# A change to a kernel

A Trainium2 kernel in raw Bass. Each change is traced through the code before it is run; then its result is given, and at the end why.

## The inputs

From the reference program:

~~~python
D_MODEL = 1024
BATCH = 1
SEQ = 256
DEPTH = 2
CTX_LEN = 256
GRID_W = 64
NORM_EPS = 1e-6
N_BRANCHES = 3
GLA_HEADS = 4
GLA_DK = D_MODEL // (2 * GLA_HEADS)
GLA_DV = D_MODEL // GLA_HEADS
GLA_QK = GLA_HEADS * GLA_DK
GLA_V = GLA_HEADS * GLA_DV
GLA_RANK = 16
GLA_TEMP = 16.0
GLA_CHUNK = 64
HEAD_DIM = 128
ATT_Q_HEADS = D_MODEL // HEAD_DIM
ATT_KV_HEADS = ATT_Q_HEADS // 4
ATT_GROUP = ATT_Q_HEADS // ATT_KV_HEADS
ATT_Q = ATT_Q_HEADS * HEAD_DIM
ATT_KV = ATT_KV_HEADS * HEAD_DIM
ROPE_THETA = 10000.0
Q_BLOCK = 128
LRU_WIDTH = D_MODEL
LRU_BLOCKS = 8
LRU_BW = LRU_WIDTH // LRU_BLOCKS
LRU_C = 8.0
LRU_CONV = 4
LRU_CONV_LEFT = 2
D_FF = 2816
FFN_CONV = 3
FFN_CONV_LEFT = 1
IN_SPLITS = (GLA_QK, GLA_QK, GLA_V, GLA_V, GLA_RANK, GLA_RANK,
             ATT_Q, ATT_KV, ATT_KV, LRU_WIDTH, LRU_WIDTH, N_BRANCHES * D_MODEL)
D_IN = 2 * GLA_QK + 2 * GLA_V + 2 * GLA_RANK + ATT_Q + 2 * ATT_KV + 2 * LRU_WIDTH + N_BRANCHES * D_MODEL
~~~

The reference program's inputs, by name, type and shape:

~~~text
x: float32 [1, 256, 1024]
c: float32 [1, 1024]
ctx: float32 [1, 256, 1024]
c_ctx: float32 [1024]
w_ada: float32 [2, 1024, 6144]
b_ada: float32 [2, 6144]
norm_gains: float32 [2, 4, 1024]
w_in: float32 [2, 1024, 9760]
gla_w_decay: float32 [2, 2, 16, 512]
gla_b_decay: float32 [2, 2, 512]
gla_norm_g: float32 [2, 1024]
att_q_norm_g: float32 [2, 128]
att_k_norm_g: float32 [2, 128]
lru_conv_w: float32 [2, 4, 1024]
lru_conv_b: float32 [2, 1024]
lru_w_gates: float32 [2, 2, 2, 8, 128, 128]
lru_b_gates: float32 [2, 2, 2, 1024]
lru_lambda: float32 [2, 2, 1024]
w_branch: float32 [2, 3, 1024, 1024]
w_out: float32 [2, 1024, 1024]
ffn_w_up: float32 [2, 1024, 5632]
ffn_conv_w: float32 [2, 3, 5632]
ffn_conv_b: float32 [2, 5632]
ffn_w_down: float32 [2, 2816, 1024]
~~~

## The kernel

This version passes the check below. Parts that the changes do not touch are left out, as marked.

~~~python
from contextlib import ExitStack
import numpy as np
import concourse.bass as bass
from concourse import mybir
F32 = mybir.dt.float32
F32R = mybir.dt.float32r
I32 = mybir.dt.int32
ALU = mybir.AluOpType
ACT = mybir.ActivationFunctionType
AX_X = mybir.AxisListType.X
P = 128
D_MODEL, SEQ, CTX, DEPTH, GRID_W = 1024, 256, 256, 2, 64
TOK = CTX + SEQ
KT = D_MODEL // P
EPS = 1e-6
HEADS, DK, DV, RANK, TEMP, CHUNK = 4, 128, 256, 16, 16.0, 64
NCH = TOK // CHUNK
AQ, AKV, HD = 8, 2, 128
BLOCKS = 8
D_FF = 2816
FT = D_FF // P
UK, UC = 4, 256
RAW, HI, LEAD = 7, 3, 2
# ... lines 24 to 73 left out
class Chain:
    def __init__(self, eng, sem):
        self.eng, self.sem, self.k = eng, sem, 0
    def link(self, ins):
        ins.then_inc(self.sem, 1)
        self.k += 1
        self.eng.wait_ge(self.sem, self.k)
def build(nc, xt, cvec, weights, w_ada, w_gate, w_lr, w_dec, params, rope, out):
    with ExitStack() as ctx:
        def sb(name, shape, dt=F32):
            return ctx.enter_context(nc.sbuf_tensor(name, shape, dt))
        def sem(name):
            return ctx.enter_context(nc.semaphore(name))
        ident = sb("ident", [P, P])
        ones = sb("ones", [P, P])
        swap = sb("swap", [P, P])
        cs = sb("cs", [P, 2, SEQ])
# ... lines 91 to 104 left out
        one, eps = sb("one", [P, 1]), sb("eps", [P, 1])
# ... lines 106 to 112 left out
        ctx.enter_context(nc.sbuf_tensor("arena", [P, slots * TOK], F32, align_bytes=64))
        def at(name, slot, shape, dt=F32, extra=0):
            size = 4 * int(np.prod(shape[1:]))
            assert slot * SLOT + extra + size <= slots * SLOT, (name, slot, size, slots)
            return nc.alloc_sbuf_tensor_at(name, shape, dt, offset=base + slot * SLOT + extra)
        def tiles(name, slot, n, dt=F32):
            return at(name, slot, [P, n, TOK], dt)
        X, H, WR, WH, M = 0, 8, 24, 24 + 2 * RAW, 24 + 2 * RAW + 2 * HI
# ... lines 121 to 133 left out
        gqk = at("gqk", M, [P, HEADS, 2, TOK])
        gv = at("gv", M + 8, [P, TOK // P, HEADS * DV])
        av = at("av", M + 16, [P, TOK // P, AKV * HD])
        ak = tiles("ak", M + 18, AKV)
        aq = tiles("aq", M + 20, AQ)
        state = at("state", M + 25, [P, 2, NCH, DV])
        gl_ke, gl_c, gl_ki, gl_ep, gl_qd = (tiles(n, M + 33 + 2 * i, 2)
# ... lines 141 to 149 stand in the diff
        xc = tiles("xc", M + 36, BLOCKS)
# ... lines 151 to 156 stand in the diff
        l_ti, l_a, l_th = (tiles(n, M + 44 + 2 * i, 2) for i, n in enumerate(("l_ti", "l_a", "l_th")))
        wgate = at("wgate", M + 50, [P, 4, P])
        mh, ml = tiles("mh", M, KT, F32R), tiles("ml", M + 36, KT, F32R)
        sqm, nt = tiles("sqm", M + 20, KT), tiles("nt", M + 28, KT)
# ... lines 161 to 163 left out
        ps = ctx.enter_context(nc.psum_tensor("ps", [P, 8, 512], F32))
# ... lines 165 to 167 left out
        s_in, s_par = sem("x_loaded"), sem("params_loaded")
        s_const, s_ready = sem("pool_consts_made"), sem("vector_consts_made")
        raw_full = [sem(f"raw_full{i}") for i in range(RAW)]
        s_hi, s_lo, s_used = sem("w_hi_made"), sem("w_lo_made"), sem("w_unit_used")
        s_gate = sem("gate_weights_full")
        ada_full = [sem(f"ada_first_full{i}") for i in range(4)]
        s_round, s_rowc = sem("ada_rounds_done"), sem("ada_rows_copied")
        s_red, s_ada = sem("ada_columns_done"), sem("ada_columns_taken")
        taken = [sem("pair0_taken"), sem("pair1_taken")]
        s_csil, s_c32 = sem("cond_silu_made"), sem("padded_cond_made")
        s_mod = sem("mod_made")
        s_sq, s_stat, s_rstd = sem("squares_made"), sem("stat_done"), sem("rstd_made")
        s_nt, s_hhi, s_h = sem("scaled_made"), sem("h_hi_made"), sem("h_made")
        s_x = sem("x_updated")
        s_sp, s_c4 = sem("softplus_parts_made"), sem("softplus_made")
        s_lrw, s_wdec = sem("lr_weights_loaded"), sem("decay_weights_loaded")
        s_lrz, s_lrh, s_lrl = sem("lr_pad_zeroed"), sem("lr_hi_made"), sem("lr_lo_made")
        s_lrp, s_lr, s_amz = sem("lr_done"), sem("lr_copied"), sem("att_mask_zeroed")
        s_gz, s_ga, s_gl, s_gm = sem("decay_logits_done"), sem("abs_made"), sem("ln_made"), sem("min_made")
# ... lines 187 to 193 stand in the diff
        s_arstd, s_anorm, s_arot, s_arope = sem("att_rstd"), sem("att_normed"), sem("att_swapped"), sem("att_roped")
        s_sc, s_nb, s_ex = sem("scores_done"), sem("neg_max_made"), sem("probs_exped")
        s_pn, s_pt, s_ptc, s_av = sem("probs_normed"), sem("probs_transposed"), sem("probsT_copied"), sem("att_out_done")
        s_ahi, s_alo = sem("att_hi"), sem("att_lo")
        s_lz, s_ltz, s_lt, s_la2 = sem("lru_logits_done"), sem("lru_logits_taken"), sem("lru_exps_made"), sem("lru_squares")
        s_lv, s_ls, s_lh = sem("lru_v_made"), sem("lru_sqrt_made"), sem("lru_h_made")
        s_c_act, s_c_dve = sem("act_chain"), sem("dve_chain")
        s_out = sem("out_stored")
        block = ctx.enter_context(nc.Block())
        def pcol(l, name):
            a, b = PCOLS[name]
            return par[:, l, a:b]
# ... lines 206 to 217 left out
        def wait_pair_taken(eng, l, name, i):
            q = PAIR_AT[l, name, i]
            eng.wait_ge(taken[q % 2], q // 2 + 1)
        def wait_pair_used(eng, q):
            eng.wait_ge(s_used, PAIR_UNIT[q + 1])
        CHUNK_ORDER = [list(range(NCH)), [3, 2, 1, 0, 7, 6, 5, 4]]
        HSCALE = HD ** -0.5
# ... lines 225 to 230 stand in the diff
            ng = len(segs_of(c0_of(l)))
            return (0 if l == 0 else 16), [(h, g) for h in range(AQ) for g in range(2 - ng, 2)]
        @block.sync
        def _(sp_):
# ... lines 235 to 251 left out
            sp_.dma_start(out, x[:, :, CTX:TOK]).then_inc(s_out, 16)
# ... lines 253 to 256 left out
        def _(pool):
            pool.dma_start(par[:], params).then_inc(s_par, 16)
            pool.dma_start(cin[:], cvec).then_inc(s_par, 16)
            pool.dma_start(cs[:], rope).then_inc(s_par, 16)
            nc.gpsimd.memset(ident[:], 0.0).then_inc(s_const, 1)
            nc.gpsimd.memset(swap[:], 0.0).then_inc(s_const, 1)
            nc.gpsimd.memset(keep[:], 1.0).then_inc(s_const, 1)
            made = 3
            def select(v, op, fill, base, pattern, mult):
                nonlocal made
                pool.wait_ge(s_const, made)
                nc.gpsimd.affine_select(out=v, in_=v, compare_op=op, fill=fill, base=base, pattern=pattern,
                                        channel_multiplier=mult).then_inc(s_const, 1)
# ... lines 270 to 302 left out
        def _(act):
            chain = Chain(act, s_c_act)
            link = chain.link
# ... lines 306 to 327 left out
            def evac_first(q):
# ... lines 329 to 345 left out
                elif name == "lx":
                    for f in range(2):
                        t = 2 * i + f
                        ins = A_(xc[:, t], pair_[:, f], ACT.Identity, scale=pcol(l, "cw")[:, 2 * KT + t:2 * KT + t + 1],
                                 bias=pcol(l, "cb")[:, t:t + 1])
# ... lines 351 to 363 left out
                elif name == "up":
# ... lines 365 to 367 left out
                    for f in range(2):
                        t = 2 * i + f
                        ins = A_(fa[j][:, f, c0:], pair_[:, f, c0:], ACT.Identity,
                                 scale=pcol(l, "fw")[:, t + 2 * FT:t + 2 * FT + 1], bias=pcol(l, "fb")[:, t:t + 1])
# ... lines 372 to 390 left out
            def edge(u):
                q = UNIT[u][4] - 1 if u < NU and UNIT[u][3] == 0 else len(PAIR_UNIT) - 2 if u == NU else -1
                if q >= 0:
                    evac_first(q)
                if u + LEAD < NU:
                    hi(u + LEAD)
                if q >= 0:
                    evac_second(q)
# ... lines 399 to 420 left out
            for l in range(DEPTH):
# ... lines 422 to 432 left out
                A_(sp[:, 1], pcol(l, "lam"), ACT.Relu, scale=-1.0).then_inc(s_sp, 1)
# ... lines 434 to 444 left out
                def decay_logs(h):
# ... lines 446 to 452 left out
                    A_(gl_ke[:], gl_ke[:], ACT.Ln, bias=one[:]).then_inc(s_gl, 1)
                def decay_exps(h):
                    n = h + HEADS * l
                    act.wait_ge(s_gc, n + 1)
                    A_(gl_ke[:], gl_ke[:], ACT.Exp, scale=1.0 / TEMP).then_inc(s_ge, 1)
                    A_(gl_ki[:], gl_c[:], ACT.Exp, scale=-1.0 / TEMP).then_inc(s_ge, 1)
                    A_(gl_ep[:], gl_c[:], ACT.Exp, scale=1.0 / TEMP).then_inc(s_ge, 1)
# ... lines 460 to 474 stand in the diff
                edge(u0 + 2)
                act.wait_ge(s_lrp, l + 1)
                A_(lr[:], ps[0:2 * LRP, 7, :], ACT.Copy).then_inc(s_lr, 1)
# ... lines 478 to 480 left out
                decay_exps(0)
                edge(u0 + 5)
# ... lines 483 to 512 stand in the diff
                    act.wait_ge(s_nb, n0 + k + 1)
                    for t in range(2):
                        ins = A_(prob[b][:, t, 0:(g + 1) * CTX], ps[:, 4 + t, 0:(g + 1) * CTX], ACT.Exp,
                                 scale=HSCALE, bias=nb[:, b, t:t + 1], accum_out=sums[:, b, t:t + 1])
# ... lines 517 to 522 left out
                def out_hi(k):
                    h, g = items[k]
                    act.wait_ge(s_av, n0 + k + 1)
# ... lines 526 to 536 stand in the diff
                for h in range(AQ):
                    even, v = h % 2 == 0, ub + 9 * h // 6 + h % 2
                    first = (2 if l == 0 else 1) * h
                    for k in ((first, first + 1) if l == 0 else (first,)):
                        probT_copy(k)
                        if k + 1 < len(items):
                            exps(k + 1)
# ... lines 544 to 551 stand in the diff
                                edge(v)
                            if h + 2 < AQ:
                                tile_rstd(AKV + h + 2, 7)
# ... lines 555 to 560 stand in the diff
                    act.wait_ge(s_lh, b) if b else None
                    for d in range(2):
                        act.wait_ge(s_lz, 2 * b + d + 1)
# ... lines 564 to 575 left out
                def lru_sqrt(n):
                    act.wait_ge(s_lv, BLOCKS * l + n + 1)
                    A_(l_tr[:], l_tr[:], ACT.Sqrt, scale=-0.25).then_inc(s_ls, 1)
# ... lines 579 to 601 left out
        def _(dve):
            chain = Chain(dve, s_c_dve)
            link = chain.link
# ... lines 605 to 685 left out
            def edge(u):
                q = UNIT[u][4] - 1 if u < NU and UNIT[u][3] == 0 else len(PAIR_UNIT) - 2 if u == NU else -1
                if u + LEAD - 4 in ADA_RUN:
                    copy_rows(ADA_RUN[u + LEAD - 4])
                if q >= 0:
                    evac_first(q)
                if u + LEAD < NU:
                    lo(u + LEAD)
                if u + LEAD - 6 in ADA_RUN:
                    take_mod(ADA_RUN[u + LEAD - 6])
                if q >= 0:
                    evac_second(q)
# ... lines 698 to 735 left out
            for l in range(DEPTH):
# ... lines 737 to 794 left out
                def decayed_k(h):
                    n = h + HEADS * l
                    k = gqk[:, h, 1:2, :].broadcast_to([P, 2, TOK])
                    wait_pair_taken(dve, l, "gqk", h)
                    dve.wait_ge(s_ge, n * 3 + 1)
                    V.tensor_tensor(gl_ke[:], gl_ke[:], k, ALU.mult).then_inc(s_go, 1)
                    dve.wait_ge(s_ge, n * 3 + 2)
                    V.tensor_tensor(gl_ki[:, :, c0:], gl_ki[:, :, c0:], k[:, :, c0:], ALU.mult).then_inc(s_go, 1)
# ... lines 803 to 809 left out
                def mask_att(h):
# ... lines 811 to 817 left out
                    for d in range(2):
                        V.copy_predicated(attm[:, d].rearrange("p (t c) -> p t c", c=P)[:, v],
                                          KEEP[:, d:d + 1].broadcast_to([P, (TOK - c0) // P, P]),
                                          ps[:, 4 + d].rearrange("p (t c) -> p t c", c=P)[:, v]).then_inc(s_attm, 1)
                def states(h, e):
                    n = h + HEADS * l
                    dve.wait_ge(s_kv, n * 4 + e + 1)
                    dve.wait_ge(s_state, n * 4 + e) if e else None
                    last = min(2 * e + 1, NCH - 2)
                    for p in range(2 * e, last + 1):
                        for d in range(2):
                            c = CHUNK_ORDER[d][p]
                            kv_ = ps[:, 6 + c % 2, DV * d:DV * (d + 1)]
                            if p == 0:
                                ins = V.tensor_copy(state[:, d, 1], kv_)
                            else:
                                ins = V.scalar_tensor_tensor(state[:, d, p + 1], state[:, d, p], g_end[:, d, c:c + 1],
                                                             kv_, ALU.mult, ALU.add)
# ... lines 836 to 854 stand in the diff
                edge(u0 + 2)
                dve.wait_ge(s_lrp, l + 1)
                V.memset(attm[:], 0.0).then_inc(s_amz, 1)
# ... lines 858 to 864 left out
                for h in range(HEADS):
# ... lines 866 to 872 left out
                        decay_min(h + 1)
                    edge(u + 1)
# ... lines 875 to 903 stand in the diff
                    dve.wait_ge(s_sc, n0 + k + 1)
                    link(V.tensor_reduce(mx[:, b], ps[:, 4:6, 0:(g + 1) * CTX], AX_X, ALU.max))
                    V.tensor_scalar(nb[:, b], mx[:, b], -HSCALE, None, ALU.mult).then_inc(s_nb, 1)
                def normalise(k):
                    g, b = items[k][1], k % 2
                    dve.wait_ge(s_ex, n0 + k + 1)
                    link(V.reciprocal(rsum[:, b], sums[:, b]))
                    for t in range(2):
                        v = prob[b][:, t, 0:(g + 1) * CTX]
                        ins = V.tensor_scalar(v, v, rsum[:, b, t:t + 1], None, ALU.mult)
                    ins.then_inc(s_pn, 1)
                def out_lo(k):
                    h, g = items[k]
                    c = slice(g * CTX, (g + 1) * CTX)
                    dve.wait_ge(s_ahi, n0 + k + 1)
                    V.tensor_tensor(bl[:, h, c], ps[:, 6, 0:SEQ], bh[:, h, c].bitcast(F32), ALU.subtract).then_inc(s_alo, 1)
# ... lines 920 to 929 stand in the diff
                ub = ua + 2
                for h in range(AQ):
                    even, v = h % 2 == 0, ub + 9 * h // 6 + h % 2
                    first = (2 if l == 0 else 1) * h
# ... lines 934 to 943 stand in the diff
                                edge(v)
                            if h + 2 < AQ:
                                tile_norm(AKV + h + 2)
# ... lines 947 to 951 left out
                def lru_v(n):
                    b = BLOCKS * l + n
                    dve.wait_ge(s_la2, b + 1)
                    V.scalar_tensor_tensor(l_tr[:], l_tr[:], 1.0, l_th[:], ALU.add, ALU.mult).then_inc(s_lv, 1)
                    link(V.scalar_tensor_tensor(l_ti[:], l_ti[:], 1.0, xc[:, n, None].broadcast_to([P, 2, TOK]),
                                                ALU.add, ALU.mult))
                def lru_h(n):
# ... lines 959 to 967 left out
                    V.tensor_tensor(xc[:, n, c0:], l_h[:, 0, c0:], l_h[:, 1, c0:], ALU.add).then_inc(s_lh, 1)
# ... lines 969 to 992 left out
        def _(pe):
            mm = nc.tensor.matmul
# ... lines 995 to 1013 left out
            def ready(l, name, i, h):
# ... lines 1015 to 1020 left out
                elif name == "b1":
                    n0, items = att_items(l)
# ... lines 1023 to 1031 left out
            def part(u, k):
# ... lines 1033 to 1045 left out
                if name == "gv" or (name, i) == ("akv", 1):
                    rows = (k,) if k < 4 else (2 * k - 8, 2 * k - 7)
                    for r in rows:
                        for x_ in ((x_hi, x_lo) if k < 4 else (x_hi,)):
                            for kk in range(nk):
                                first = h == 0 and k < 4 and kk == 0 and x_ is x_hi and r % 2 == 0
                                ins = mm(dst[:, r // 2, 256 * (r % 2):256 * (r % 2 + 1)],
                                         x_[:, UK * h + kk, r * P:(r + 1) * P], w[:, kk, :], start=first,
                                         stop=h == m - 1 and k >= 4 and kk == nk - 1 and r % 2 == 1,
                                         skip_group_check=True)
# ... lines 1056 to 1071 left out
            def parts(u, a, b):
                for k in range(a, b):
                    part(u + k // 6, k % 6)
# ... lines 1075 to 1082 left out
            for l in range(DEPTH):
# ... lines 1084 to 1095 left out
                t_first = c0 // P
# ... lines 1097 to 1101 left out
                                 lr[d * LRP:d * LRP + RANK, :], start=True, stop=True)
                    ins.then_inc(s_gz, 1)
                def ke_transposes(h):
# ... lines 1105 to 1111 stand in the diff
                            ins = nc.tensor.transpose(ps[:, 6 + d, t * P:(t + 1) * P], gl_ke[:, d, t * P:(t + 1) * P],
                                                      ident[:])
                    ins.then_inc(s_keT, 1)
                def gla_att(h):
# ... lines 1116 to 1122 stand in the diff
                            ins = mm(ps[:, 4 + d, c], gl_ki[:, d, c], gl_qd[:, d, c], start=True, stop=True)
                    ins.then_inc(s_att, 1)
                def gla_kv(h, e):
                    n = h + HEADS * l
                    pe.wait_ge(s_keTc, n + 1)
                    pe.wait_ge(s_state, n * 4 + e) if e else None
# ... lines 1129 to 1134 left out
                    ins.then_inc(s_kv, 1)
                def gla_out(h):
                    n = h + HEADS * l
# ... lines 1138 to 1169 stand in the diff
                    for k in range(KT):
                        mm(ps[:, 7, :], lrh[:, k, :], x_[:, k, :], start=k == 0 and x_ is hh, stop=False)
# ... lines 1172 to 1178 left out
                decays(0)
                parts(u0 + 3, 0, 18)
# ... lines 1181 to 1192 stand in the diff
                        decays(h + 1)
                    if h == 0:
                        wait_pair_taken(pe, l, "gv", 0)
                    else:
                        wait_pair_taken(pe, l, "gv", h)
                    gla_kv(h, 0)
# ... lines 1199 to 1219 stand in the diff
                    pe.wait_ge(s_ex, n0 + k) if k else None
                    for t in range(2):
                        r0 = g * CTX + t * P
# ... lines 1223 to 1236 left out
                def att_out(k):
# ... lines 1238 to 1240 left out
                    for st in range(2 * g + 2):
                        ins = mm(ps[:, 6, 0:SEQ], av[:, st, kv * HD:(kv + 1) * HD], probT[b][:, st, :],
                                 start=st == 0, stop=st == 2 * g + 1)
                    ins.then_inc(s_av, 1)
# ... lines 1245 to 1260 stand in the diff
                for h in range(AQ):
                    b = 9 * h
                    if l == 0:
                        k = 2 * h
                        scores(k + 1)
                        pe.wait_ge(s_arope, min(AKV + h + 2, A_TILES))
# ... lines 1267 to 1274 left out
                        if h + 2 < AQ:
                            pe.wait_ge(s_aln, AKV + h + 2 + 1)
# ... lines 1277 to 1283 left out
                    else:
                        if h + 1 < AQ:
                            scores(h + 1)
                        pe.wait_ge(s_arope, A_TILES * l + min(AKV + h + 2, A_TILES))
# ... lines 1288 to 1293 left out
                        if h + 2 < AQ:
                            pe.wait_ge(s_aln, A_TILES * l + AKV + h + 2 + 1)
# ... lines 1296 to 1345 left out
def lay_out(inputs):
# ... lines 1347 to 1352 left out
    for l in range(DEPTH):
# ... lines 1354 to 1358 left out
        parts = {
            "gqk": units(w_in, [np.concatenate([tile(q0, h), tile(k0, h)]) for h in range(HEADS)]),
# ... lines 1361 to 1416 left out
~~~

## The check

Each version is built for the chip and then run in the instruction-level simulator with its race detector on. The run must end, and the outputs must be finite and agree with the reference within bounds. A version can fail by a data race, a semaphore race, a deadlock, NaN or inf, wrong values, a read of memory that it has not written, or a refusal by the build. The simulator fills memory that was never written with NaN and refuses most reads of bytes that still belong to an earlier tile.

## Change 1, to the kernel above

~~~diff
--- before.py
+++ after.py
@@ -141,9 +141,9 @@
                                             for i, n in enumerate(("gl_ke", "gl_c", "gl_ki", "gl_ep", "gl_qd")))
         keT = at("keT", M + 43, [P, 2, TOK // P, P])
         attm = tiles("attm", M + 45, 2)
-        go = at("go", M + 47, [P, TOK // P, DV])
+        go = tiles("go", M + 47, 2)
         lr = at("lr", M + 49, [2 * LRP, TOK])
-        gstat = at("gstat", M + 50, [P, 2, TOK // P])
+        gstat = tiles("gstat", M + 50, 1)
         prob = [tiles(f"prob{i}", M + 8 + 2 * i, 2) for i in range(2)]
         probT = [at(f"probT{i}", M + 12 + 2 * i, [P, TOK // P, SEQ]) for i in range(2)]
         bh, bl = tiles("bh", M + 20, KT, F32R), tiles("bl", M + 28, KT, F32R)
@@ -151,6 +151,8 @@
         asq = [tiles(f"asq{i}", M + 44 + i, 1) for i in range(2)]
         arot = [at(f"arot{i}", s_, [P, 2, SEQ]) for i, s_ in enumerate((M + 46, M + 49))]
         astat = [tiles(f"astat{i}", M + 47 + i, 1) for i in range(2)]
+        akst = [tiles(f"akst{i}", M + 35 + i, 1) for i in range(AKV)]
+        akrot = [at(f"akrot{i}", M + 33 + i, [P, 2, SEQ]) for i in range(AKV)]
         mixed = tiles("mixed", M + 8, KT)
         ev = tiles("ev", M + 16, 2)
         l_tr = tiles("l_tr", M + 18, 2)
@@ -187,7 +189,7 @@
         s_gc, s_ge, s_go, s_qd = sem("cum_made"), sem("decay_exps_made"), sem("decayed_k_made"), sem("decayed_q_made")
         s_keT, s_keTc, s_att, s_attm = sem("keT_done"), sem("keT_copied"), sem("gla_att_done"), sem("gla_att_masked")
         s_kv, s_state, s_o = sem("kv_done"), sem("states_made"), sem("gla_o_done")
-        s_ostat, s_oT, s_orstd, s_on = sem("o_rows_scaled"), sem("o_transposed"), sem("o_rstd"), sem("o_normed")
+        s_osq, s_ostat, s_orstd, s_on = sem("o_squares"), sem("o_stat"), sem("o_rstd"), sem("o_normed")
         s_prod, s_mix, s_evh, s_b = sem("product_made"), sem("mixed_made"), sem("split_hi_made"), sem("split_pairs_made")
         s_eva, s_fs = sem("centre_made"), sem("ffn_silu")
         s_asq, s_asd, s_aln = sem("att_squares"), sem("att_stat_done"), sem("att_ln_made")
@@ -225,6 +227,9 @@
         A_TILES = AQ + AKV
         def att_tile(t):
             return ak[:, t] if t < AKV else aq[:, t - AKV]
+        def att_bufs(l, t):
+            n = A_TILES * l + t
+            return (akst[t], akst[t], akrot[t]) if t < AKV else (asq[n % 2], astat[n % 2], arot[n % 2])
         def att_from(l, t):
             return 0 if t < AKV else c0_of(l)
         def att_items(l):
@@ -460,15 +465,31 @@
                 def keT_copy(h):
                     act.wait_ge(s_keT, h + HEADS * l + 1)
                     A_(keT[:].rearrange("p d t k -> p d (t k)"), ps[:, 6:8], ACT.Copy).then_inc(s_keTc, 1)
-                t_first = c0 // P
                 def out_squares(h):
                     act.wait_ge(s_o, h + HEADS * l + 1)
-                    for t in range(t_first, TOK // P):
-                        ins = A_(go[:, t], ps[:, 4 + t // 2, DV * (t % 2):DV * (t % 2 + 1)], ACT.Square,
-                                 accum_out=gstat[:, 0, t:t + 1])
-                    link(ins)
-                    link(A_(gstat[:, 1, t_first:], gstat[:, 0, t_first:], ACT.Ln, scale=1.0 / DV, bias=eps[:]))
-                    A_(gstat[:, 1, t_first:], gstat[:, 1, t_first:], ACT.Exp, scale=-0.5).then_inc(s_orstd, 1)
+                    A_(go[:, :, c0:], ps[:, 4:6, c0:], ACT.Square).then_inc(s_osq, 1)
+                def out_rstd(h):
+                    n = h + HEADS * l
+                    act.wait_ge(s_ostat, n + 1)
+                    act.wait_ge(s_on, n) if n else None
+                    link(A_(gstat[:, 0, c0:], ps[:, 6, c0:], ACT.Ln, scale=1.0 / DV, bias=eps[:]))
+                    A_(gstat[:, 0, c0:], gstat[:, 0, c0:], ACT.Exp, scale=-0.5).then_inc(s_orstd, 1)
+                def tile_square(t):
+                    n = A_TILES * l + t
+                    if t >= AKV:
+                        wait_pair_taken(act, l, "aq", (t - AKV) // 2)
+                    else:
+                        wait_pair_taken(act, l, "akv", 0)
+                    act.wait_ge(s_asd, n - 1) if n > 1 else None
+                    A_(att_bufs(l, t)[0][:, 0, att_from(l, t):], att_tile(t)[:, att_from(l, t):], ACT.Square).then_inc(s_asq, 1)
+                def tile_rstd(t, bank):
+                    n, c = A_TILES * l + t, att_from(l, t)
+                    act.wait_ge(s_asd, n + 1)
+                    act.wait_ge(s_anorm, n - 1) if n > 1 else None
+                    v = att_bufs(l, t)[1][:, 0, c:]
+                    A_(v, ps[:, bank, c:], ACT.Ln, scale=1.0 / HD, bias=eps[:]).then_inc(s_aln, 1)
+                    act.wait_ge(s_aln, n + 1)
+                    A_(v, v, ACT.Exp, scale=-0.5).then_inc(s_arstd, 1)
                 if l == 0:
                     edge(u0)
                 edge(u0 + 1)
@@ -483,30 +504,23 @@
                 for h in range(HEADS):
                     u = u0 + 6 + 4 * h
                     edge(u)
+                    if h:
+                        out_rstd(h - 1)
                     keT_copy(h)
                     edge(u + 1)
                     if h < HEADS - 1:
                         decay_logs(h + 1)
+                    else:
+                        tile_square(0)
+                        tile_square(1)
                     edge(u + 2)
                     if h < HEADS - 1:
                         decay_exps(h + 1)
+                    else:
+                        tile_rstd(0, 4)
+                        tile_rstd(1, 5)
                     edge(u + 3)
                     out_squares(h)
-                def tile_square(t):
-                    n = A_TILES * l + t
-                    if t >= AKV:
-                        wait_pair_taken(act, l, "aq", (t - AKV) // 2)
-                    else:
-                        wait_pair_taken(act, l, "akv", 0)
-                    act.wait_ge(s_asd, n - 1) if n > 1 else None
-                    A_(asq[n % 2][:, 0, att_from(l, t):], att_tile(t)[:, att_from(l, t):], ACT.Square).then_inc(s_asq, 1)
-                def tile_rstd(t, bank):
-                    n, c = A_TILES * l + t, att_from(l, t)
-                    act.wait_ge(s_asd, n + 1)
-                    act.wait_ge(s_anorm, n - 1) if n > 1 else None
-                    A_(astat[n % 2][:, 0, c:], ps[:, bank, c:], ACT.Ln, scale=1.0 / HD, bias=eps[:]).then_inc(s_aln, 1)
-                    act.wait_ge(s_aln, n + 1)
-                    A_(astat[n % 2][:, 0, c:], astat[n % 2][:, 0, c:], ACT.Exp, scale=-0.5).then_inc(s_arstd, 1)
                 n0, items = att_items(l)
                 def exps(k):
                     g, b = items[k][1], k % 2
@@ -526,11 +540,11 @@
                     A_(bh[:, h, g * CTX:(g + 1) * CTX], ps[:, 6, 0:SEQ], ACT.Copy).then_inc(s_ahi, 1)
                 ua = first_unit(l, "aq", 1)
                 edge(ua)
-                for t in range(4):
+                out_rstd(HEADS - 1)
+                for t in (2, 3):
                     tile_square(t)
-                    if t:
-                        tile_rstd(t - 1, 3 + t)
-                tile_rstd(3, 7)
+                for t in (2, 3):
+                    tile_rstd(t, 2 + t)
                 edge(ua + 1)
                 exps(0)
                 ub = ua + 2
@@ -544,8 +558,8 @@
                         if k == first:
                             if even:
                                 edge(v)
-                            if h + 2 < AQ:
-                                tile_square(AKV + h + 2)
+                            if h == 0:
+                                tile_square(AKV + 2)
                         out_hi(k)
                         if k == first:
                             if not even:
@@ -555,6 +569,8 @@
                         if k != first or l:
                             if even:
                                 edge(v + 1)
+                            if h + 3 < AQ:
+                                tile_square(AKV + h + 3)
                 act.wait_ge(s_c4, l + 1)
                 def lru_tanhs(n):
                     b = BLOCKS * l + n
@@ -836,19 +852,28 @@
                         if p < last:
                             link(ins)
                     ins.then_inc(s_state, 1)
-                t_first = c0 // P
-                def scale_rows(h):
+                def norm_out(h):
                     dve.wait_ge(s_orstd, h + HEADS * l + 1)
-                    for t in range(t_first, TOK // P):
-                        ins = V.tensor_scalar(go[:, t], ps[:, 4 + t // 2, DV * (t % 2):DV * (t % 2 + 1)],
-                                              gstat[:, 1, t:t + 1], None, ALU.mult)
-                    ins.then_inc(s_ostat, 1)
-                def norm_out(h):
-                    dve.wait_ge(s_oT, h + HEADS * l + 1)
-                    for v in range(2):
-                        ins = V.tensor_scalar(gqk[:, h, v, c0:], ps[:, 6 + v, c0:],
-                                              pcol(l, "g_gla")[:, h * 2 + v:h * 2 + v + 1], None, ALU.mult)
+                    for t in range(2):
+                        ins = V.scalar_tensor_tensor(gqk[:, h, t, c0:], ps[:, 4 + t, c0:],
+                                                     pcol(l, "g_gla")[:, h * 2 + t:h * 2 + t + 1], gstat[:, 0, c0:],
+                                                     ALU.mult, ALU.mult)
                     ins.then_inc(s_on, 1)
+                def tile_norm(t):
+                    n, v, c = A_TILES * l + t, att_tile(t), att_from(l, t)
+                    gq = pcol(l, "g_qk")
+                    col = AQ + t if t < AKV else t - AKV
+                    dve.wait_ge(s_arstd, n + 1)
+                    V.scalar_tensor_tensor(v[:, c:], v[:, c:], gq[:, col:col + 1], att_bufs(l, t)[1][:, 0, c:],
+                                           ALU.mult, ALU.mult).then_inc(s_anorm, 1)
+                def tile_rope(t, bank):
+                    n, v = A_TILES * l + t, att_tile(t)[:, CTX:]
+                    dve.wait_ge(s_anorm, n + 1)
+                    rot = att_bufs(l, t)[2]
+                    V.tensor_tensor(rot[:, 1], v, cs[:, 0], ALU.mult)
+                    dve.wait_ge(s_arot, n + 1)
+                    link(V.tensor_tensor(rot[:, 0], ps[:, bank, 0:SEQ], cs[:, 1], ALU.mult))
+                    V.tensor_tensor(v, rot[:, 0], rot[:, 1], ALU.add).then_inc(s_arope, 1)
                 if l == 0:
                     edge(u0)
                 edge(u0 + 1)
@@ -875,29 +900,20 @@
                     states(h, 1)
                     if h < HEADS - 1:
                         decay_sums(h + 1)
+                    edge(u + 2)
                     states(h, 2)
-                    edge(u + 2)
                     states(h, 3)
                     if h < HEADS - 1:
                         decayed_k(h + 1)
+                    else:
+                        tile_norm(0)
+                        tile_norm(1)
                     edge(u + 3)
+                    if h == HEADS - 1:
+                        tile_rope(0, 4)
+                        tile_rope(1, 5)
                     if h < HEADS - 1:
                         decayed_q(h + 1)
-                    scale_rows(h)
-                def tile_norm(t):
-                    n, v, c = A_TILES * l + t, att_tile(t), att_from(l, t)
-                    gq = pcol(l, "g_qk")
-                    col = AQ + t if t < AKV else t - AKV
-                    dve.wait_ge(s_arstd, n + 1)
-                    V.scalar_tensor_tensor(v[:, c:], v[:, c:], gq[:, col:col + 1], astat[n % 2][:, 0, c:],
-                                           ALU.mult, ALU.mult).then_inc(s_anorm, 1)
-                def tile_rope(t, bank):
-                    n, v = A_TILES * l + t, att_tile(t)[:, CTX:]
-                    dve.wait_ge(s_anorm, n + 1)
-                    V.tensor_tensor(arot[n % 2][:, 1], v, cs[:, 0], ALU.mult)
-                    dve.wait_ge(s_arot, n + 1)
-                    link(V.tensor_tensor(arot[n % 2][:, 0], ps[:, bank, 0:SEQ], cs[:, 1], ALU.mult))
-                    V.tensor_tensor(v, arot[n % 2][:, 0], arot[n % 2][:, 1], ALU.add).then_inc(s_arope, 1)
                 n0, items = att_items(l)
                 def row_max(k):
                     g, b = items[k][1], k % 2
@@ -920,10 +936,10 @@
                 ua = first_unit(l, "aq", 1)
                 edge(ua)
                 norm_out(HEADS - 1)
-                for t in range(4):
+                for t in (2, 3):
                     tile_norm(t)
-                for t in range(4):
-                    tile_rope(t, 4 + t)
+                for t in (2, 3):
+                    tile_rope(t, 2 + t)
                 edge(ua + 1)
                 row_max(0)
                 normalise(0)
@@ -934,10 +950,10 @@
                     for k in ((first, first + 1) if l == 0 else (first,)):
                         if k + 1 < len(items):
                             row_max(k + 1)
+                        if k + 1 < len(items):
+                            normalise(k + 1)
                         if k == first and even:
                             edge(v)
-                        if k + 1 < len(items):
-                            normalise(k + 1)
                         out_lo(k)
                         if k == first:
                             if not even:
@@ -1105,7 +1121,7 @@
                     n = h + HEADS * l
                     pe.wait_ge(s_go, n * 2 + 1)
                     if n:
-                        pe.wait_ge(s_on, n)
+                        pe.wait_ge(s_orstd, n)
                         pe.wait_ge(s_state, 4 * n)
                     for d in range(2):
                         for t in range(TOK // P):
@@ -1116,7 +1132,7 @@
                     n = h + HEADS * l
                     pe.wait_ge(s_go, n * 2 + 2)
                     pe.wait_ge(s_qd, n + 1)
-                    pe.wait_ge(s_ostat, n) if n else None
+                    pe.wait_ge(s_on, n) if n else None
                     for d in range(2):
                         for t in range(t_first, TOK // P):
                             c = slice(t * P, (t + 1) * P)
@@ -1138,32 +1154,39 @@
                     if h < HEADS - 1:
                         pe.wait_ge(s_gm, n + 2)
                     pe.wait_ge(s_attm, n * 2 + 2)
-                    vals = slice(DV * h, DV * (h + 1))
-                    for t in range(t_first, TOK // P):
+                    for d in range(2):
+                        for t in range(t_first, TOK // P):
+                            c = slice(t * P, (t + 1) * P)
+                            for v in range(2):
+                                mm(ps[:, 4 + v, c], gv[:, t, DV * h + v * P:DV * h + (v + 1) * P], attm[:, d, c],
+                                   start=d == 0 and t == t_first, stop=False, skip_group_check=True)
+                    for p in range(1, NCH):
                         for d in range(2):
-                            mm(ps[:, 4 + t // 2, DV * (t % 2):DV * (t % 2 + 1)], attm[:, d, t * P:(t + 1) * P], gv[:, t, vals],
-                               start=d == 0 and t % 2 == 0, stop=False, skip_group_check=True)
-                    pe.wait_ge(s_state, n * 4 + 4)
-                    for t in range(t_first, TOK // P):
-                        for d in range(2):
-                            for c in (2 * t, 2 * t + 1):
-                                p = CHUNK_ORDER[d].index(c)
-                                if p == 0:
-                                    continue
-                                r = slice((c % 2) * CHUNK, (c % 2 + 1) * CHUNK)
-                                ins = mm(ps[r, 4 + t // 2, DV * (t % 2):DV * (t % 2 + 1)],
-                                         gl_qd[:, d, c * CHUNK:(c + 1) * CHUNK], state[:, d, p], start=False,
-                                         stop=d == 1 and t % 2 == 1, tile_position=(0, (c % 2) * CHUNK),
-                                         skip_group_check=True)
+                            c = CHUNK_ORDER[d][p]
+                            if p % 2 or p == NCH - 1:
+                                pe.wait_ge(s_state, n * 4 + (p - 1) // 2 + 1)
+                            if c * CHUNK < c0:
+                                continue
+                            cc = slice(c * CHUNK, (c + 1) * CHUNK)
+                            for v in range(2):
+                                ins = mm(ps[:, 4 + v, cc], state[:, d, p, v * P:(v + 1) * P], gl_qd[:, d, cc],
+                                         start=False, stop=d == 1 and p == NCH - 1, skip_group_check=True)
                     ins.then_inc(s_o, 1)
-                def out_transposes(h):
+                def out_stat(h):
                     n = h + HEADS * l
-                    pe.wait_ge(s_ostat, n + 1)
+                    pe.wait_ge(s_osq, n + 1)
                     pe.wait_ge(s_state, 4 * n + 4)
                     for v in range(2):
-                        for t in range(t_first, TOK // P):
-                            ins = nc.tensor.transpose(ps[:, 6 + v, t * P:(t + 1) * P], go[:, t, v * P:(v + 1) * P], ident[:])
-                    ins.then_inc(s_oT, 1)
+                        ins = mm(ps[:, 6, c0:], ones[:], go[:, v, c0:], start=v == 0, stop=v == 1)
+                    ins.then_inc(s_ostat, 1)
+                def tile_stat(t, bank):
+                    n, c = A_TILES * l + t, att_from(l, t)
+                    pe.wait_ge(s_asq, n + 1)
+                    mm(ps[:, bank, c:], ones[:], att_bufs(l, t)[0][:, 0, c:], start=True, stop=True).then_inc(s_asd, 1)
+                def tile_swap(t, bank):
+                    n = A_TILES * l + t
+                    pe.wait_ge(s_anorm, n + 1)
+                    mm(ps[:, bank, 0:SEQ], swap[:], att_tile(t)[:, CTX:], start=True, stop=True).then_inc(s_arot, 1)
                 parts(u0, 0, 12)
                 pe.wait_ge(s_lrh, l + 1)
                 for x_ in (hh, hl):
@@ -1181,12 +1204,9 @@
                 for h in range(HEADS):
                     u = u0 + 6 + 4 * h
                     parts(u, 0, 2)
-                    if h:
-                        out_transposes(h - 1)
-                    parts(u, 2, 4)
+                    ke_transposes(h)
+                    parts(u, 2, 5)
                     gla_att(h)
-                    parts(u, 4, 5)
-                    ke_transposes(h)
                     parts(u, 5, 8)
                     pe.wait_ge(s_attm, (h + HEADS * l) * 2 + 2)
                     if h < HEADS - 1:
@@ -1199,21 +1219,26 @@
                     parts(u, 8, 10)
                     gla_kv(h, 1)
                     parts(u, 10, 13)
+                    if h == HEADS - 1:
+                        tile_stat(0, 4)
+                        tile_stat(1, 5)
                     gla_kv(h, 2)
                     parts(u, 13, 18)
                     gla_kv(h, 3)
-                    parts(u, 18, 20)
-                    gla_out(h)
-                    parts(u, 20, 24)
+                    if h == HEADS - 1:
+                        for t in range(2):
+                            pe.wait_ge(s_aln, A_TILES * l + t + 1)
+                            tile_swap(t, 4 + t)
+                        parts(u, 18, 22)
+                        pe.wait_ge(s_arope, A_TILES * l + 2)
+                        gla_out(h)
+                    else:
+                        parts(u, 18, 20)
+                        gla_out(h)
+                    parts(u, 22 if h == HEADS - 1 else 20, 23)
+                    out_stat(h)
+                    parts(u, 23, 24)
                 n0, items = att_items(l)
-                def tile_stat(t, bank):
-                    n, c = A_TILES * l + t, att_from(l, t)
-                    pe.wait_ge(s_asq, n + 1)
-                    mm(ps[:, bank, c:], ones[:], asq[n % 2][:, 0, c:], start=True, stop=True).then_inc(s_asd, 1)
-                def tile_swap(t, bank):
-                    n = A_TILES * l + t
-                    pe.wait_ge(s_anorm, n + 1)
-                    mm(ps[:, bank, 0:SEQ], swap[:], att_tile(t)[:, CTX:], start=True, stop=True).then_inc(s_arot, 1)
                 def scores(k):
                     h, g = items[k]
                     pe.wait_ge(s_arope if g else s_anorm, A_TILES * l + AKV + h + 1)
@@ -1245,16 +1270,16 @@
                 ua = first_unit(l, "aq", 1)
                 ub = ua + 2
                 parts(ua, 0, 2)
-                out_transposes(HEADS - 1)
                 pe.wait_ge(s_on, HEADS * (l + 1))
-                for t in range(4):
-                    tile_stat(t, 4 + t)
-                    parts(ua, 2 + t, 3 + t)
-                parts(ua, 6, 8)
-                for t in range(4):
+                pe.wait_ge(s_orstd, HEADS * (l + 1))
+                parts(ua, 2, 4)
+                for t in (2, 3):
+                    tile_stat(t, 2 + t)
+                parts(ua, 4, 10)
+                for t in (2, 3):
                     pe.wait_ge(s_aln, A_TILES * l + t + 1)
-                    tile_swap(t, 4 + t)
-                    parts(ua, 8 + t, 9 + t)
+                    tile_swap(t, 2 + t)
+                parts(ua, 10, 12)
                 wait_pair_taken(pe, l, "akv", 1)
                 pe.wait_ge(s_arope, A_TILES * l + 4)
                 scores(0)
~~~

### Trace

1. Hunks in order.
 - Layout: `go` becomes [P,2,TOK] at M+47..48, `gstat` takes all of M+50, and new `akst` (M+35, M+36) and `akrot` (M+33, M+34) appear.
 - Semaphores: `s_oT` goes, `s_osq` comes, and `s_ostat` is now raised by PE. `att_bufs` is added.
 - ACT: `out_squares` covers banks 4:6, `out_rstd` reads bank 6, and tiles 0 and 1 move into head 3. Later squares run one head earlier.
 - DVE: `scale_rows` goes and `norm_out` reads banks 4,5. `edge(u + 2)` precedes `states(h, 2)`, and `normalise(k + 1)` precedes `edge(v)`.
 - PE: `ke_transposes` precedes `gla_att`. `gla_out` yields transposed output, `out_stat` replaces the transposes, and tile stats and swaps use banks 4,5.

2. `gla_out` values. Before, lhsT=`attm` and rhs=`gv` gave [query, dv]. Now lhsT=`gv` (128 columns) and rhs=`attm` gives [dv half v, query] in bank 4+v. The state product swaps in the same way: `state[:, d, p, v*P:...]` is [dk,128] and `gl_qd` is [dk,64]. Contraction stays on partitions, so the values agree.

3. Does `start` destroy a partial sum? It is set once per bank, at d=0, t=t_first. The Trainium skill's PSUM page says `first_mm` clears the bits of the whole bank and later unflagged writes overwrite where the bit is clear. So t=1..3 overwrite and d=1 adds. Correct.

4. State waits. `states(h,e)` makes indices 1,2 at e=0, 3,4 at e=1, 5,6 at e=2, and 7 at e=3 (last=6). The PE waits at p=1,3,5,7 ask for 4n+1, +2, +3, +4. p=2, 4 and 6 use indices already covered. For l=1 (c0=256), d=0 takes p=4..7 as chunks 4..7 and d=1 takes p=4..7 as 7,6,5,4, so `ins` is the p=7, d=1, v=1 product. Every index is ordered.

5. Output norm chain. `s_o` → ACT squares banks 4:6 into `go`, `s_osq` → PE sums both halves through `ones` into bank 6 after `s_state` 4n+4, `s_ostat` → ACT Ln(sum/256+eps), link, Exp, `s_orstd` → DVE reads banks 4,5 with one PSUM tensor, a pointer scalar and SBUF `gstat`, which is legal. Is `gstat` overwritten early? `out_rstd` waits `s_on` ≥ n, which means the previous head's norm is done. Closed. The next `go` write waits `s_o`, which PE issues after `out_stat`.

6. Banks for the next head. `ke_transposes(h)` writes 6,7 after `s_orstd` ≥ n (the bank 6 read) and `s_state` ≥ 4n. `gla_att(h)` writes 4,5 after `s_on` ≥ n. Both hold for n=1, 4 and 7.

7. Does moving `ke_transposes` ahead of `gla_att` free `gl_ki` too early? `keT_copy` no longer implies `gla_att` finished. `decay_exps(h + 1)` overwrites `gl_ki` after `s_gc`, and DVE's sums follow decays, which PE issues after `s_attm` ≥ 2n+2. The mask reads the finished `gla_att`. `decay_logs(h + 1)` also sits behind decays. The order survives by another path.

8. Could `gla_att(h)` waiting on `s_on` deadlock? It would if DVE ran `mask_att(h)` before `norm_out(h - 1)`. That order is in the omitted loop lines. ACT's `edge(u)`, then `out_rstd(h - 1)`, needs PE work already issued, and no higher `s_on` count than `gla_att(h - 1)` already waited for. Nothing printed shows the bad order.

9. Early tiles, head 3 (n=0,1 for l=0; 10,11 for l=1). `tile_stat(0,4)` and `(1,5)` follow `s_attm`, so the mask has left 4,5, and no decays run for h=3. ACT raises `s_aln` after reading the bank, and PE waits 1, then 2, before the swaps. The swap waits `s_anorm`, raised by `tile_norm` after `states(3,3)`, which needs `gla_kv(3,3)`, issued before the swap. PE then waits `s_arope` ≥ 2 before `gla_out` writes 4,5. DVE's `edge(u+3)` lies before rope, and PE stands at part 22 of 24, inside unit u+3. That edge does not evacuate the unfinished pair. No cycle is visible.

10. Aliases. `akst` overlays `gl_c`, whose visible last readers are ACT's own `decay_exps(3)`. `akrot` overlays `gl_ke`, last read by `ke_transposes(3)`; DVE passed `s_kv`, downstream of it. `akst1` shares M+36 with `xc[:,0]`, and ACT's `tile_rstd(3)` waits `s_anorm` ≥ 2 first, before that write. `bl` (M+28..35) has its upper slots written by later heads on DVE. `asq`, `astat` and `arot` over `keT`, `attm`, `go`, `lr` are first used after `out_stat(3)`. `gstat` grows over a slot that `wgate` also uses. The gate load's wait is omitted, so it cannot be judged.

11. Is akv 0 taken when `tile_square(0)` runs after `edge(u + 1)`? The unit table is omitted. Two units per pair give 9 pairs before head 3's u, which fits four gqk, four gv and akv 0, leaving akv 1 and aq 0. The position is plausible.

12. Tiles 2,3. PE waits `s_on` and `s_orstd` ≥ 4(l+1), then uses banks 4,5. ACT's `2 + t` gives 4,5, and PE and DVE match. `tile_square(3)` needs `s_asd` ≥ 2, met. `scores(0)` follows `s_arope` ≥ 4.

13. Later squares. Tile 4 goes at h=0, and tiles 5..9 at the ends of h=0..4; `tile_rstd` takes 4..9 at h=0..5. Each is squared once, in order. Tile 6 (aq pair 2) now comes after `edge(ub+2)` in h=1; the old place was after `edge(ub+3)`, with evacuations falling on pair boundaries, so ub+2 already sufficed. Tile 8 (pair 3) comes after `edge(ub+5)`. With consecutive aq pairs, pair 3 is evacuated at ub+4.

14. `normalise(k + 1)` before `edge(v)`: it needs `exps(k+1)`, which ACT runs after `probT_copy(k)`. The edge prepares weights for unit v+2, which PE has not reached. `edge(u+2)` before `states(h,2)` needs units up to u+1, done by part 12, while PE blocks only at part 18. Both moves are free of a cycle.

15. Removed names: no printed line still uses `s_oT`, `scale_rows` or the ACT/DVE `t_first`.

16. No fault follows from the printed lines. The riskiest access is the head 3 reuse of banks 4,5 between stats, swaps and `gla_out`, closed by `pe.wait_ge(s_arope, A_TILES * l + 2)`. What remains open is the omitted order of units, the gate load and where DVE runs `norm_out(h - 1)`. The forecast is a pass.

Verdict before the run: it passes the check (chance of passing: 80 in 100).

### Result

The version passed the check. It also gave the right result on a Trainium2 chip.

## Why change 1 passed

A near version deadlocked:

~~~text
DeadlockException: Deadlock detected!
simulate(): machine quiescent with 25 timeline(s) still parked — deadlock:
  core 0 I-1067: parked on SemWait { wait: SyncWait { sync_type: semaphore, id: 186, ant_name: Some("lru_logits_done"), wait_mode: sem_ge_imm, wait_value: Some(2), wait_reg: None }, receive_overhead_ns: 8 }
  core 0 I-1412: parked on SemWait { wait: SyncWait { sync_type: semaphore, id: 124, ant_name: Some("pair1_taken"), wait_mode: sem_ge_imm, wait_value: Some(6), wait_reg: None }, receive_overhead_ns: 4 }
[cut]
~~~

From that version to this one (the hunks that bear on the fault; 14 others are left out):

~~~diff
--- before.py
+++ after.py
@@ -544,5 +547,4 @@
                     tile_rstd(t, 2 + t)
                 edge(ua + 1)
-                tile_square(4)
                 exps(0)
                 ub = ua + 2
@@ -557,7 +559,7 @@
                             if even:
                                 edge(v)
+                            if h == 0:
+                                tile_square(AKV + 2)
                         out_hi(k)
-                        if (k != first or l) and h + 3 < AQ:
-                            tile_square(AKV + h + 3)
                         if k == first:
                             if not even:
@@ -568,4 +570,6 @@
                             if even:
                                 edge(v + 1)
+                            if h + 3 < AQ:
+                                tile_square(AKV + h + 3)
                 act.wait_ge(s_c4, l + 1)
                 def lru_tanhs(n):
~~~

`tile_square(t)` makes ACT wait until the aq pair holding that tile is taken. Tile 4 is `(4 - 2) // 2` = pair 1, in units `ua` and `ua + 1`; by `UNIT[u][4] - 1` it is evacuated at `edge(ub)`, where `ub = ua + 2`. The passing code calls `tile_square(AKV + 2)` only under `if h == 0`, after `edge(v)` with v = ub.

The near version called `tile_square(4)` after `edge(ua + 1)` and before `exps(0)`. ACT's `edge(ub)` then lay behind the wait, and so did DVE's: `normalise(0)` needs `s_ex` from `exps(0)`. Whichever engine takes the pair, the wait cannot be met.

The message fits. `pair1_taken` ≥ 6 means `q // 2 + 1` = 6 with q odd, so q = 11. That is aq pair 1 of layer 0 if gqk 4, gv 4, akv 2 and aq 0 come first. I-1412 is likely ACT's wait; the message names no engine. I-1067 on `lru_logits_done` is likely a later waiter stuck behind it, in left-out code.

The near version also put tile 6 of layer 1 before the odd head's `edge(v)`, the edge that takes its pair. This was not run: `out_hi(k)` came before that wait, so DVE could still reach its own edge, and it closes a cycle only if ACT's part of the edge is needed to take the pair, which the left-out lines decide. The passing code has it after.

The deciding rule comes from the code: an engine must not wait for an evacuation that lies behind the wait in its own program.

The trace in hindsight. The forecast was right. Step 13 decided it: the pair each moved square waits for, against the edge that takes it. It counted tiles 6 and 8 correctly (h=1 gives `ub + 2`, h=3 gives `ub + 5`), but of tile 4 it said only "Tile 4 goes at h=0", without checking pair 1 against `edge(ub)`, the placement the near version broke. Steps 8, 10 and 11 rested on left-out lines: where DVE runs `norm_out(h - 1)`, the gate load beside the larger `gstat`, and the unit order. The pass settles the first two for the simulator. The near message's q = 11 agrees with step 11's order, since its 9 pairs plus akv 1 and aq 0 make 11 before aq pair 1.

To carry over. When work that waits for a taken pair is moved earlier across evacuation edges, compute for the first tile and each odd and even head which edge takes that pair, in every layer. Check that this edge precedes the wait on the same engine, and that the other evacuating engine can reach its own edge without it.
